# A change to a kernel

A Trainium2 kernel in raw Bass. Each change is traced through the code before it is run; then its result is given, and at the end why.

## The inputs

From the reference program:

~~~python
D_MODEL = 1024
BATCH = 1
SEQ = 512
DEPTH = 2
N_A_LAYERS = DEPTH // 2
N_B_LAYERS = DEPTH - N_A_LAYERS
SSM_EXPAND = 2
D_INNER = SSM_EXPAND * D_MODEL
SSM_HEAD_DIM = 64
SSM_HEADS = D_INNER // SSM_HEAD_DIM
SSM_GROUPS = 4
SSM_STATE = 128
CONV_WIDTH = 4
CHUNK = 256
CONV_DIM = D_INNER + 2 * SSM_GROUPS * SSM_STATE
SSM_IN_DIM = D_INNER + CONV_DIM + SSM_HEADS
MLA_HEADS = 16
QK_NOPE = 64
QK_ROPE = 32
V_HEAD = 64
Q_LORA = 384
KV_LORA = 256
ROPE_BASE = 10000.0
Q_BLOCK = 128
MLA_IN_DIM = Q_LORA + MLA_HEADS * V_HEAD
EPS = 1e-6
DEPTH_2 = 1
CHUNK_2 = 128
A_WIDTH = D_MODEL
A_HEADS = 8
A_HEAD_DIM = A_WIDTH // A_HEADS
B_WIDTH = D_MODEL
B_GROUPS = 16
B_GROUP_DIM = B_WIDTH // B_GROUPS
CONV_WIDTH_2 = 3
D_FF = ((8 * D_MODEL // 3 + 127) // 128) * 128
N_IN = 2 * A_WIDTH + 3 * B_WIDTH + 2 * D_MODEL
_drawn_inputs = setup_inputs
def setup_inputs(seed=0):
    out = dict(first_inputs(seed))
    for name, value in second_inputs(seed + 1).items():
        if name != "x":
            out[name + "_2"] = value
    return out
def setup_inputs(seed=0):
    import zlib
    import numpy as np
    out = dict(_drawn_inputs(seed))
    spreads = {}
    factors = {'g_pre': 3.906,
     'ssm_conv_b': 4.161,
     'ssm_g_out': 6.064,
     'kv_g_in': 8.0,
     'kv_g_latent': 8.0,
     'mla_g_q': 8.0,
     'g_final': 82.313,
     'sgu_norm_2': 100.375,
     'sgu_b_2': 92.041,
     'ffn2_norm_2': 20.116,
     'ssm_D': 2.926,
     'ffn1_norm_2': 8.0,
     'mix_norm_2': 3.879,
     'conv_w_2': 3.138,
     'w_proj_b_2': 3.172}
    for name, (base, spread) in spreads.items():
        noise = np.random.default_rng([zlib.crc32(name.encode()), seed]).standard_normal(out[name].shape)
        drawn = base * np.exp(spread * noise) if base else spread * noise
        out[name] = __import__('jax').numpy.asarray(drawn.astype(out[name].dtype))
    for name, factor in factors.items():
        out[name] = (out[name] * factor).astype(out[name].dtype)
    return out
~~~

## The kernel

This version passes the check below. Parts that the changes do not touch are left out, as marked.

~~~python
from collections import defaultdict
from contextlib import ExitStack
import numpy as np
import concourse.bass as bass
from concourse import mybir
F32 = mybir.dt.float32
F32R = mybir.dt.float32r
BF16 = mybir.dt.bfloat16
I32 = mybir.dt.int32
ACT = mybir.ActivationFunctionType
ALU = mybir.AluOpType
AX = mybir.AxisListType
D = 1024
S = 512
KT = D // 128
EPS = 1e-6
FT = 22
# ... lines 18 to 24 stand in the diff
PI = float(np.float32(np.pi)) - 2e-7
OFF = [0, 512, 896, 1152]
# ... lines 27 to 56 left out
def unit_order():
    seq = [("ssm_in", 40)]
# ... lines 59 to 70 left out
    for f in ("ffn1", "ffn2"):
# ... lines 72 to 74 left out
        if f == "ffn1":
# ... lines 76 to 81 left out
            seq += [("mix_out", n) for n in range(8)]
    return seq
def head_steps():
    out = [[("q", 0, 0), ("k", 0, 0), ("q", 0, 1)], [("q", 0, 2), ("k", 0, 1)]]
# ... lines 86 to 91 stand in the diff
        nonlocal no
        no += 1
# ... lines 94 to 120 left out
    def unit(n):
# ... lines 122 to 170 left out
    def next(self):
        self.n += 1
        return self.h, self.n
# ... lines 174 to 177 left out
    def up(self):
        self.n += 1
        return self.h
# ... lines 181 to 184 left out
    def wait_ge(self, sem, value):
        if self.met.get(sem.name, 0) < value:
            self.met[sem.name] = value
            self.engine.wait_ge(sem, value)
class Banks:
    def __init__(self):
        self.bank, self.full, self.empty, self.before, self.top = {}, {}, {}, {}, {}
    def place(self, key, bank, full, empty):
        self.bank[key], self.full[key], self.empty[key] = bank, full, empty
        self.before[key] = self.top.get(bank)
        self.top[bank] = key
class Ring:
    def __init__(self, ids):
        self.ids, self.at = ids, 0
    def next(self):
        b = self.ids[self.at % len(self.ids)]
        self.at += 1
        return b
class Squares:
    def __init__(self):
        self.slot, self.square, self.folded, self.gone = {}, {}, {}, {}
# ... lines 206 to 208 left out
        self.square[key] = self.n
# ... lines 210 to 215 left out
    def fold(self, key):
        self.folded[key] = len(self.folded) + 1
# ... lines 218 to 220 left out
def build_in(nc, dr, out, top):
    def sem(name):
        return top.enter_context(nc.semaphore(name))
    def sb(name, shape, dt=F32, stack=top, side="right"):
        return stack.enter_context(nc.sbuf_tensor(name, shape, dt, side=side))
    def low(name, shape, dt, stack):
        return sb(name, shape, dt, stack, "left")
    wr = [low(f"wr{i}", [128, 1024], F32R, top) for i in range(NS)]
    wl = [low(f"wl{i}", [128, 1024], F32R, top) for i in range(NS)]
    XR = low("XR", [128, KT, S], F32R, top)
    XL = low("XL", [128, KT, S], F32R, top)
    raw = [sb(f"raw{i}", [128, 1024]) for i in range(NR)]
    H = sb("H", [128, KT, S])
    SQ = [sb(f"SQ{i}", [128, S]) for i in range(2)]
    ACC = sb("ACC", [128, S])
    TB = sb("TB", [128, S])
    RS = sb("RS", [128, S])
# ... lines 238 to 243 left out
    SV, SS, RN, RQ, RT, RP, GV, GW, GN = [sb(n, [128, 4]) for n in ("SV", "SS", "RN", "RQ", "RT", "RP", "GV", "GW",
                                                                     "GN")]
    gain2 = sb("gain2", [128, KT])
    PB = [top.enter_context(nc.psum_tensor(f"pb{i}", [128, S], F32)) for i in range(8)]
    ph = ExitStack()
    YN = sb("YN", [128, 16, S], F32, ph)
    SZ = [sb(f"SZ{i}", [128, S], F32, ph) for i in range(2)]
    ph2 = ExitStack()
# ... lines 252 to 264 stand in the diff
    NCT = low("NCT", [128, 4, 32], F32, ph2)
    CMT = low("CMT", [128, 4, 32], F32, ph2)
    negA = low("negA", [128, 1], F32, ph2)
    prior = low("prior", [128, 1], F32, ph2)
# ... lines 269 to 273 left out
    CQ = low("CQ", [128, 2, 3, S], F32R, ph)
    CK = low("CK", [128, 2, 2, S], F32R, ph)
    KH = [low(f"KH{i}", [128, S], F32, ph) for i in range(4)]
    PT = [low(f"PT{i}", [128, 1280], F32, ph) for i in range(2)]
    PP = [low(f"PP{i}", [128, 1280], F32, ph) for i in range(3)]
# ... lines 279 to 281 left out
    TQ = low("TQ", [128, S], F32, ph)
    RK = low("RK", [128, S], F32, ph)
    TA = low("TA", [128, S], F32, ph)
    TS = low("TS", [128, S], F32, ph)
    OT = low("OT", [128, S], F32, ph)
    st4 = [low(f"st4{i}", [128, 4, 4], F32, ph) for i in range(3)]
    craw = [PP[0][:, 0:512], PP[0][:, 512:1024], PP[1][:, 0:512], PP[1][:, 512:1024], PP[2][:, 0:512]]
# ... lines 289 to 316 left out
    X, Kk, C = [SZ[1][:, 128 * i:128 * i + 128] for i in range(3)]
    def col(name, i=0):
        at = cols[name][0] + i
        return vec[:, at:at + 1]
    s_raw = [sem(f"s_raw{i}") for i in range(NR)]
    s_x = [sem(f"s_x{i}") for i in range(KT)]
    s_vec, s_pos, s_bias, s_ws, s_out = sem("s_vec"), sem("s_pos"), sem("s_bias"), sem("s_ws"), sem("s_out")
    s_hi, s_lo, s_unit = sem("s_hi"), sem("s_lo"), sem("s_unit")
    s_xhi, s_xlo = sem("s_xhi"), sem("s_xlo")
    s_res = sem("s_res")
    s_sq, s_fold, s_sums, s_sv = sem("s_sq"), sem("s_fold"), sem("s_sums"), sem("s_sv")
    s_groot, s_root, s_spread, s_rs, s_vroot = [sem("s_" + n) for n in ("groot", "root", "spread", "rs", "vroot")]
    s_const, s_warm = sem("s_const"), sem("s_warm")
# ... lines 330 to 337 left out
    s_zed, s_zsilu, s_zg, s_ynorm = sem("s_zed"), sem("s_zsilu"), sem("s_zg"), sem("s_ynorm")
    s_yhi, s_ylo = sem("s_yhi"), sem("s_ylo")
    s_rotarg, s_sin, s_rot = sem("s_rotarg"), sem("s_sin"), sem("s_rot")
    s_craw, s_kr, s_krope, s_ckhi, s_cklo = [sem("s_" + n) for n in ("craw", "kr", "krope", "ckhi", "cklo")]
    s_cqhi, s_cqlo = sem("s_cqhi"), sem("s_cqlo")
    s_rk, s_tq, s_sg, s_sgs, s_v, s_vt = sem("s_rk"), sem("s_tq"), sem("s_sg"), sem("s_sgs"), sem("s_v"), sem("s_vt")
# ... lines 344 to 346 left out
    s_val, s_ot, s_gain, s_mlo = sem("s_val"), sem("s_ot"), sem("s_gain"), sem("s_mlo")
    s_hn, s_ga, s_gs, s_up, s_hg, s_hhi, s_hlo = [sem("s_" + n) for n in ("hn", "ga", "gs", "up", "hg", "hhi", "hlo")]
    s_vg, s_vsq, s_vgn, s_ug, s_ugg = [sem("s_" + n) for n in ("vg", "vsq", "vgn", "ug", "ugg")]
    s_mt, s_g1, s_gu, s_yahi, s_yalo = [sem("s_" + n) for n in ("mt", "g1", "gu", "yahi", "yalo")]
    s_c1, s_mid, s_cwx, s_ybhi, s_yblo = [sem("s_" + n) for n in ("c1", "mid", "cwx", "ybhi", "yblo")]
    s_e, s_es, s_proj, s_mg, s_mghi, s_mglo = [sem("s_" + n) for n in ("e", "es", "proj", "mg", "mghi", "mglo")]
# ... lines 353 to 358 stand in the diff
    spreads = {n: i for i, n in enumerate(("x", "g0", "g1", "g2", "g3", "kv", "ck", "cq", "both", "first", "mix", "f2",
                                           "fin0", "fin1"))}
    sums_no = {n: i + 1 for i, n in enumerate(("x", "g0", "g1", "g2", "g3", "kv", "ck", "cq", "m1", "m2", "mx", "f2",
# ... lines 362 to 368 left out
    def whole(name, n):
        return s_unit, unit[name, n] + 1
    def tile_x(stage, t):
        return 8 * stage + t + 1
# ... lines 373 to 385 left out
    bk = Banks()
    ring, tring, cring = Ring([0, 1, 4, 5, 6, 7]), Ring([2, 3]), Ring([4, 5])
    for what, n, *more in steps:
        if what == "tile":
            if n == 33:
                ring, tring = Ring([0, 1]), Ring([2, 7])
# ... lines 392 to 420 left out
    for n in range(4):
        bk.place(("oa", n), 4 + n, whole("ssm_out_a", 7), (s_res, n + 1))
# ... lines 423 to 429 stand in the diff
        bk.place(("kd", n), n, whole("kv_down", 3), (s_craw, n + 1) if n < 2 else (s_kr, 1))
    bk.place("sum kv", 3, (s_sums, sums_no["kv"]), (s_sv, taken["kv"]))
    ring = Ring([4, 5, 6, 0, 1])
    for i, n in enumerate(MLA_ORDER):
        bk.place(("mi", n), ring.next(), whole("mla_in", n), (s_craw, 3 + n) if n < 3 else (s_sg, n - 2))
        if i == 0:
# ... lines 436 to 442 stand in the diff
        if i == 10:
            bk.place("spread cq", 3, (s_spread, spreads["cq"] + 1), (s_tq, 1))
    for hf in range(2):
# ... lines 446 to 453 stand in the diff
                bk.place(("q", g, i), ring.next(), (s_qp, 3 * g + i + 1), (s_qe, 2 * g + i + 1) if i < 2 else
# ... lines 455 to 462 stand in the diff
        if h < 16:
# ... lines 464 to 466 left out
        if h >= 2:
# ... lines 468 to 480 stand in the diff
            bk.place((name, up, t), ring.next(), whole(name + "_in", FT * up + t),
                     (s_up if up else s_ga, FT * f + t + 1))
            if f == 0 and j == 1:
                bk.place("sum m", 3, (s_sums, sums_no["m2"]), (s_sv, taken["m2"]))
# ... lines 485 to 494 left out
        if f == 1:
            for p in range(2):
                bk.place(("last", p), ring.next(), (s_last, p + 1), (s_res, 40 + p))
                b = 3 if p == 0 else ring.next()
                bk.place(("sum", p), b, (s_sums, sums_no[f"fin{p}"]), (s_sv, taken[f"fin{p}"]))
                bk.place(("spread", p), b, (s_spread, spreads[f"fin{p}"] + 1), (s_fin, 8 * p + 8))
# ... lines 501 to 512 stand in the diff
        if j >= 2:
            bk.place(("mt", j - 2), mring.next(), (s_mt, j - 1), (s_g1, j - 1))
    ring = Ring([0, 1, 2, 4, 5, 6, 7])
# ... lines 516 to 558 left out
    def _(e):
        w = Waits(e)
        n_unit = [0]
        def take(name, n):
            j = unit[name, n]
            assert j == n_unit[0]
            n_unit[0] += 1
            w.wait_ge(s_lo, j + 1)
            return wr[j % NS], wl[j % NS]
        def opened(key):
            old = bk.before[key]
            if old is not None:
                w.wait_ge(*bk.empty[old])
            return PB[bk.bank[key]]
        def three(o, r, l, xr, xl, first, last):
            e.matmul(o, r, xr, start=first, stop=False)
            e.matmul(o, r, xl, start=False, stop=False)
            return e.matmul(o, l, xr, start=False, stop=last)
# ... lines 577 to 635 left out
        def decays(q):
            w.wait_ge(s_chh, 1)
# ... lines 638 to 644 stand in the diff
            y = opened(("y", q))
# ... lines 646 to 652 left out
        def first_mixer():
# ... lines 654 to 673 left out
            for n in range(4):
                o = opened(("ob", n))
                for u in range(2):
# ... lines 677 to 681 left out
                    m.then_inc(s_unit, 1)
        def latents():
            for k in range(4):
                r, l = take("kv_down", k)
                for t in (2 * k, 2 * k + 1):
                    w.wait_ge(s_xlo, tile_x(1, t))
# ... lines 688 to 693 left out
                m.then_inc(s_unit, 1)
            def side(i):
                if i == 0:
# ... lines 697 to 703 stand in the diff
                if i == 10:
# ... lines 705 to 755 left out
        def turn_most(h):
            w.wait_ge(s_pwd, h + 1)
            w.wait_ge(s_pwa, h + 1)
            turn(opened(("pt", h, 0)), h, 0, 0).then_inc(s_turn, 1)
# ... lines 760 to 762 left out
        def turn_rest(h):
# ... lines 764 to 769 stand in the diff
                    h = 2 * j + p
                    w.wait_ge(s_pt, 3 * h + piece)
# ... lines 772 to 782 stand in the diff
                    scores(h)
                if h >= 2:
# ... lines 785 to 793 stand in the diff
                    w.wait_ge(s_xlo, tile_x(3, t))
                    c = slice(128 * t, 128 * t + 128)
                    m = three(o[:, :], r[:, c], l[:, c], XR[:, t, :], XL[:, t, :], t == 0, t == KT - 1)
                    if n == 7 and t < KT - 1:
                        m.then_inc(s_mlo, 1)
                m.then_inc(s_unit, 1)
# ... lines 800 to 860 left out
        def second_mixer():
            for hf in range(2):
                for k in range(4):
                    r, l = take("mix_v", 4 * hf + k)
                    for t in (2 * k, 2 * k + 1):
                        c = slice(512 * (t % 2), 512 * (t % 2) + 512)
                        if t == 6 and hf == 0:
                            sums("mx")
                        if t == 6 and hf == 1:
# ... lines 870 to 876 stand in the diff
                            m = e.matmul(o[:, :], XL[:, t, tk], r[:, c], start=False, stop=t == 7)
                    m.then_inc(s_unit, 1)
# ... lines 879 to 904 left out
        w.wait_ge(s_const, N_CONST)
# ... lines 906 to 913 left out
    def _(e):
        w = Waits(e)
        c = a_step
        n_hi = [0]
# ... lines 918 to 924 stand in the diff
            if j >= NS:
                w.wait_ge(s_unit, j - NS + 1)
            e.activation(wr[j % NS][:, 0:width(j)], raw[j % NR][:, 0:width(j)], ACT.Copy).then_inc(s_hi, 1)
        def square(key, src, gain=1.0):
            i = sq.slot.get(key)
            if i is None:
                e.activation(accs[key[0]][:, :], src, ACT.Square, scale=gain).then_inc(s_sq, 1)
                return
            if sq.gone[key] is not None:
                w.wait_ge(*sq_gone(sq.gone[key]))
            e.activation(SQ[i][:, :], src, ACT.Square, scale=gain).then_inc(s_sq, 1)
        def x_hi(t, src, gain):
            if gain is None:
                e.activation(XR[:, t, :], src, ACT.Copy).then_inc(s_xhi, 1)
            else:
                e.activation(XR[:, t, :], src, ACT.Copy, scale=gain).then_inc(s_xhi, 1)
        def gate(what, n):
# ... lines 942 to 948 left out
            elif what == "zgate":
                w.wait_ge(s_zg, n + 1)
# ... lines 951 to 953 left out
        def side(what, *m):
            if what == "prior":
                w.wait_ge(s_cm, 1)
                e.activation(HQ[:, :], CM[:, :], ACT.Copy).then_inc(s_hq, 1)
                w.wait_ge(s_hq, 1)
                for q in range(4):
# ... lines 960 to 965 stand in the diff
                w.wait_ge(*bk.full["decay", h])
# ... lines 967 to 979 left out
                e.activation(diag, diag, ACT.Exp, scale=-1.0).then_inc(s_ll, 1)
        def y_hi(t):
            w.wait_ge(s_ynorm, t + 1)
            e.activation(YR[:, t, :], YN[:, t, :], ACT.Copy).then_inc(s_yhi, 1)
        def after_residual(stage, n, session, st, gain):
            w.wait_ge(s_res, 8 * stage + n + 1)
            square((session, n), H[:, n, :])
# ... lines 987 to 996 stand in the diff
                        side(*x)
                elif what == "dt":
                    w.wait_ge(s_dtabs, 1)
                    e.activation(T1[:, :], T1[:, :], ACT.Exp, scale=-1.0).then_inc(s_dtexp, 1)
                elif what == "zed":
                    i = n % 2
                    w.wait_ge(s_zed, n + 1)
# ... lines 1004 to 1009 stand in the diff
                    y_hi(n)
            for k in range(8):
                hi()
                if k == 0:
                    for x in last_gates:
                        gate(*x)
# ... lines 1016 to 1036 stand in the diff
                        x_hi(i, H[:, i, :], col("g_pre1", i))
            w.wait_ge(*whole("kv_down", 3))
            for t in range(6, KT):
                x_hi(t, H[:, t, :], col("g_pre1", t))
            for i, n in enumerate(MLA_ORDER):
                hi()
                if i == 0:
# ... lines 1044 to 1056 stand in the diff
            for hf in range(2):
                hi()
                for i in range(4):
                    w.wait_ge(*bk.full["v", hf, i])
                    w.wait_ge(s_groot, 5)
                    e.activation(VT[:, i, 512 * hf:512 * hf + 512], PB[bk.bank["v", hf, i]][:, :], ACT.Copy,
                                 scale=RT[:, i:i + 1]).then_inc(s_vt, 1)
        def turned(h, piece, b, c0, c1):
# ... lines 1065 to 1067 left out
            e.activation(PT[h % 2][:, c0:c1], PB[b][:, 0:c1 - c0], ACT.Copy).then_inc(s_pt, 1)
        def attention():
            hi()
            hi()
            for h in range(18):
# ... lines 1073 to 1083 left out
                if h < 16:
# ... lines 1085 to 1087 left out
                        w.wait_ge(s_turn, 3 * (h - 3) + 3)
                    for i, b, at in ((3, 2, 0), (2, 3, 0), (0, 3, 384), (1, 4, 0)):
# ... lines 1090 to 1112 stand in the diff
            for j in range(2 * FT):
                hi()
                for i in ffn_turn(f, j):
# ... lines 1116 to 1119 left out
                    else:
                        w.wait_ge(s_hg, FT * f + t + 1)
                        e.activation(HRS[f][:, t, :], UPS[f][t % 2][:, :], ACT.Copy).then_inc(s_hhi, 1)
            for c in range(KT):
                for n in range(3):
                    hi()
                if f == 0 or c < KT - 1:
# ... lines 1127 to 1143 stand in the diff
                    w.wait_ge(s_gu, j - 1)
                    e.activation(YA[:, 0, j - 2, :], G1[i][:, :], ACT.Copy).then_inc(s_yahi, 1)
                if j < 8:
                    w.wait_ge(s_ug, j + 1)
                    e.activation(UG[:, j, :], UG[:, j, :], ACT.Gelu_apprx_tanh).then_inc(s_ugg, 1)
            for j in range(8):
# ... lines 1150 to 1152 left out
                e.activation(YB[:, 0, j, :], CW[j % 2][:, :], ACT.Copy).then_inc(s_ybhi, 1)
# ... lines 1154 to 1184 left out
        for p in range(2):
            tk = slice(256 * p, 256 * p + 256)
            w.wait_ge(s_res, 40 + p)
            e.activation(TB[:, tk], H[:, 7, tk], ACT.Square).then_inc(s_lastsq, 1)
        for n in range(1, KT, 2):
            w.wait_ge(s_fin, 8 + n + 1)
            e.dma_start(out[n][:, 256:512], H[:, n, 256:512]).then_inc(s_out, 16)
    @block.vector
    def _(e):
# ... lines 1194 to 1196 left out
        def lo():
            j = n_lo[0]
# ... lines 1199 to 1209 stand in the diff
            e.tensor_tensor(wl[j % NS][:, 0:width(j)], raw[j % NR][:, 0:width(j)],
                            wr[j % NS][:, 0:width(j)].bitcast(F32), ALU.subtract).then_inc(s_lo, 1)
        def fold(*key):
            w.wait_ge(s_sq, sq.square[key])
            acc = accs[key[0]]
            if key[1] > 1:
                w.wait_ge(s_fold, sq.folded[key[0], key[1] - 1])
            i = sq.slot[key]
            e.tensor_tensor(acc[:, :], acc[:, :], SQ[i][:, :], ALU.add).then_inc(s_fold, 1)
        def x_lo(st, t, src, gain):
            w.wait_ge(s_xhi, tile_x(st, t))
            r = XR[:, t, :].bitcast(F32)
            if gain is None:
                e.tensor_tensor(XL[:, t, :], src, r, ALU.subtract).then_inc(s_xlo, 1)
            else:
                e.scalar_tensor_tensor(out=XL[:, t, :], in0=src, scalar=gain, in1=r, op0=ALU.mult,
                                       op1=ALU.subtract).then_inc(s_xlo, 1)
        def then(sem_, last):
            return sem_ if last else c.up()
        def newton(dst, done, k=slice(0, 4)):
# ... lines 1230 to 1353 left out
        def residual(stage, n, key, half=False):
            w.wait_ge(*bk.full[key])
            o = PB[bk.bank[key]]
            if half:
                e.scalar_tensor_tensor(out=H[:, n, :], in0=o[:, :], scalar=0.5, in1=H[:, n, :], op0=ALU.mult,
                                       op1=ALU.add).then_inc(s_res, 1)
            else:
                e.tensor_tensor(H[:, n, :], H[:, n, :], o[:, :], ALU.add).then_inc(s_res, 1)
        def after_residual(n, session, st, gain):
            if n >= 2:
                fold(session, n - 1)
            if gain is not None:
                x_lo(st, n, H[:, n, :], col(gain, n))
# ... lines 1367 to 1400 left out
        def first_mixer():
            for what, n, *more in steps:
# ... lines 1403 to 1434 left out
                elif what == "ysplit":
                    w.wait_ge(*whole("ssm_in", 14))
                    y_lo(n)
            for k in range(8):
# ... lines 1439 to 1441 left out
                lo()
                for t in (2 * k, 2 * k + 1):
                    if t + 2 < 16:
# ... lines 1445 to 1465 stand in the diff
                        x_lo(2, i, H[:, i, :], col("g_pre1", i))
                    root("kv")
            for t in range(6, KT):
                x_lo(2, t, H[:, t, :], col("g_pre1", t))
            for i, n in enumerate(MLA_ORDER):
                lo()
                if i == 0:
                    row_scale("kv")
                    w.wait_ge(s_rs, 2)
                    w.wait_ge(*whole("kv_down", 3))
                    for t in range(2):
                        e.tensor_tensor(craw[t], PB[t][:, :], RS[:, :], ALU.mult).then_inc(s_craw, 1)
                        w.wait_ge(s_ckhi, t + 1)
# ... lines 1479 to 1497 stand in the diff
                    w.wait_ge(c.h, c.n)
                    for k in range(1, 4):
# ... lines 1500 to 1506 stand in the diff
                    sum_of("cq", 384)
                if i == 10:
# ... lines 1509 to 1512 left out
                    e.tensor_copy(TS[96:128, :], PB[3][96:128, :]).then_inc(s_tq, 1)
                o = PB[bk.bank["mi", n]]
                w.wait_ge(*bk.full["mi", n])
                if n < 3:
                    e.tensor_tensor(craw[2 + n], o[:, :], RS[:, :], ALU.mult).then_inc(s_craw, 1)
                    w.wait_ge(s_cqhi, n + 1)
                    e.scalar_tensor_tensor(out=CQ[:, 1, n, :], in0=craw[2 + n], scalar=col("g_q", n),
                                           in1=CQ[:, 0, n, :].bitcast(F32), op0=ALU.mult,
                                           op1=ALU.subtract).then_inc(s_cqlo, 1)
# ... lines 1522 to 1558 left out
        def attention():
            project(-1)
            for h in range(18):
# ... lines 1562 to 1576 left out
                if 1 <= h <= 16:
                    pp, sm = PP[(h - 1) % 3], st4[(h - 1) % 3]
                    p = pp[:, POFF[3]:POFF[3] + 512]
                    w.wait_ge(s_tot, h)
# ... lines 1581 to 1586 stand in the diff
                    w.wait_ge(s_sgs, 8)
                    e.tensor_tensor(OT[:, :], PB[7][:, :], SG[:, j, :], ALU.mult).then_inc(s_ot, 1)
                    x_lo(3, j, OT[:, :], None)
# ... lines 1590 to 1606 stand in the diff
                fold("m2", 7)
            if f == 0 and j == 1:
                w.wait_ge(s_sums, sums_no["m2"])
# ... lines 1610 to 1613 left out
                e.tensor_tensor(RP[:, :], RN[:, :], RN[:, :], ALU.mult).then_inc(c.up(), 1)
                w.wait_ge(c.h, c.n)
                e.tensor_tensor(RP[:, :], RP[:, :], PB[3][:, 4:8], ALU.mult).then_inc(s_sv, 1)
                w.wait_ge(s_sv, taken["m2"])
# ... lines 1618 to 1627 left out
                    e.scalar_tensor_tensor(out=H[:, n, :], in0=H[:, n, :], scalar=col("g_final", n), in1=PB[3][:, :],
                                           op0=ALU.mult, op1=ALU.mult).then_inc(s_hn, 1)
# ... lines 1630 to 1661 left out
        def second_mixer():
            for hf in range(2):
                for k in range(4):
                    lo()
                    if k == 0 and hf == 0:
                        fold("mx", 7)
                    if k == 3 and hf == 0:
# ... lines 1669 to 1674 stand in the diff
            e.tensor_scalar(SV[:, :], vr[:, :], 1.0 / D, EPS, ALU.mult, ALU.add).then_inc(c.up(), 1)
# ... lines 1676 to 1678 left out
            for i in range(4):
# ... lines 1680 to 1686 stand in the diff
                    o = PB[bk.bank["mt", k]]
# ... lines 1688 to 1800 left out
    def _(e):
        w = Waits(e)
        c = g_step
        e.memset(ident[:, :], 0.0).then_inc(s_const, 1)
        e.memset(ones[:, :], 1.0).then_inc(s_const, 1)
        e.memset(tri[:, :], 1.0).then_inc(s_const, 1)
        e.memset(identb[:, :], 0.0).then_inc(s_const, 1)
# ... lines 1808 to 1814 stand in the diff
                        pattern=[[-1, 128]], channel_multiplier=1).then_inc(s_const, 1)
        e.affine_select(out=tri[:, :], in_=tri[:, :], compare_op=ALU.is_ge, fill=0.0, base=0, pattern=[[1, S]],
# ... lines 1817 to 1830 stand in the diff
            w.wait_ge(c.h, c.n)
# ... lines 1832 to 1847 left out
        for key, dst in (("g0", GN), ("g1", GN), ("g2", GN), ("g3", GN), ("ck", RT), ("cq", GN)):
# ... lines 1849 to 1853 left out
            for i in range(3):
# ... lines 1855 to 1857 left out
                w.wait_ge(c.h, c.n)
# ... lines 1859 to 1865 stand in the diff
                            wr[j % NS][:, 0:width(j)].bitcast(F32), ALU.subtract).then_inc(s_lo, 1)
# ... lines 1867 to 1888 left out
    up = z["kv_w_up"].reshape(256, 16, 128)
# ... lines 1890 to 1900 left out
    f["mla_out"] = lhs_tiles(z["mla_w_out"][0], np.arange(1024))
# ... lines 1902 to 1914 left out
    def fold(a):
        return a.reshape(-1, 128).T
# ... lines 1917 to 1934 left out
    dr = {}
    for n, a in f.items():
        dt = I32 if n == "positions" else F32
        dr[n] = nc.dram_tensor("in_" + n, a.shape, dt, kind="ExternalInput").ap()
    out = nc.dram_tensor("out_0", (8, 128, 512), F32, kind="ExternalOutput").ap()
    for n in ("ffn1_out", "ffn2_out"):
        dr[n] = Units(dr[n])
# ... lines 1942 to 1957 left out
~~~

## The check

Each version is built for the chip and then run in the instruction-level simulator with its race detector on. The run must end, and the outputs must be finite and agree with the reference within bounds. A version can fail by a data race, a semaphore race, a deadlock, NaN or inf, wrong values, a read of memory that it has not written, or a refusal by the build. The simulator fills memory that was never written with NaN and refuses most reads of bytes that still belong to an earlier tile.

## Change 1, to the kernel above

~~~diff
--- before.py
+++ after.py
@@ -18,7 +18,7 @@
 NR = 4
 NS = 3
 AHEAD = NS - 1
-N_CONST = 16
+N_CONST = 17
 BIG = -3.0e38
 SCALE = 96 ** -0.5
 MAGIC = 12582912.0
@@ -86,6 +86,9 @@
     for g in (1, 2, 3):
         out += [[("q", g, 0), ("k", g, 0)], [("q", g, 1)], [("q", g, 2)], [("k", g, 1)]]
     return out + [[], [], []]
+OUT_PARTS = {13: [(0, 0), (0, 1)], 14: [(0, 2), (0, 3), (0, 4)], 15: [(0, 5), (1, 0), (1, 1)],
+             16: [(1, 2), (1, 3), (1, 4), (1, 5)], 17: [(0, 6), (1, 6)],
+             18: [(2, 0), (2, 1), (2, 2), (2, 3), (0, 7), (1, 7), (2, 4), (2, 5), (2, 6), (2, 7)]}
 def ssm_steps():
     steps, due, gates, no = [], [], [], 0
     def tile(n):
@@ -252,13 +255,13 @@
     LL = [low(f"LL{i}", [128, 2, 1664], F32, ph2) for i in range(2)]
     BC = low("BC", [128, 2, S], F32, ph2)
     tri = low("tri", [128, S], F32, ph2)
-    pick = low("pick", [64, 32], F32R, ph2)
+    pick = low("pick", [128, 32], F32R, ph2)
     before = low("before", [128, 128], F32, ph2)
     U = [low(f"U{i}", [128, S + 3], F32, ph2) for i in range(2)]
     CV = [low(f"CV{i}", [128, S], F32, ph2) for i in range(2)]
     XD = low("XD", [128, 4, 4, 128], F32, ph2)
     CB = [low(f"CB{i}", [128, 1280], F32, ph2) for i in range(2)]
-    CH = low("CH", [64, S], F32R, ph2)
+    CH = low("CH", [128, S], F32R, ph2)
     HQ = low("HQ", [128, 128], F32R, ph2)
     DT, T1, T2, T3, CM = [low(n, [128, 128], F32, ph2) for n in ("DT", "T1", "T2", "T3", "CM")]
     DTT = low("DTT", [128, 4, 32], F32, ph2)
@@ -353,6 +356,8 @@
     s_last, s_lastsq, s_fin = sem("s_last"), sem("s_lastsq"), sem("s_fin")
     seq = unit_order()
     unit = {name: i for i, name in enumerate(seq)}
+    POOL_LO = range(unit["qa", 0], unit["qb", 3] + 1)
+    DVE_HI = range(unit["qa", 0], unit["mla_out", 1] + 1)
     steps, last_gates, tail = ssm_steps()
     convs = [x[1] for x in steps if x[0] == "conv"]
     conv_no = {n: i for i, n in enumerate(convs)}
@@ -423,7 +428,7 @@
     bk.place("spread g2", 2, (s_spread, spreads["g2"] + 1), (s_ynorm, 12))
     bk.place("sum g3", 3, (s_sums, sums_no["g3"]), (s_sv, taken["g3"]))
     bk.place("spread g3", 2, (s_spread, spreads["g3"] + 1), (s_ynorm, 16))
-    ring = Ring([0, 1, 2])
+    ring = Ring([0, 1, 2, 4])
     for n in range(4):
         bk.place(("ob", n), ring.next(), whole("ssm_out_b", 2 * n + 1), (s_res, 5 + n))
     for n in range(3):
@@ -436,7 +441,7 @@
             bk.place("spread kv", 3, (s_spread, spreads["kv"] + 1), (s_rs, 2))
         if i == 2:
             bk.place("sum ck", 7, (s_sums, sums_no["ck"]), (s_sv, taken["ck"]))
-        if i == 4:
+        if i == 5:
             bk.place("spread ck", 7, (s_spread, spreads["ck"] + 1), (s_rk, 1))
         if i == 8:
             bk.place("sum cq", 3, (s_sums, sums_no["cq"]), (s_sv, taken["cq"]))
@@ -446,8 +451,11 @@
         for i in range(4):
             bk.place(("v", hf, i), ring.next(), (s_v, 3 * hf + i + 1) if i < 3 else whole("ukv_v", hf),
                      (s_vt, 4 * hf + i + 1))
-    ring = Ring([0, 1])
     pieces = head_steps()
+    def place_parts(h):
+        for n, t in OUT_PARTS.get(h, ()):
+            if t == 0:
+                bk.place(("mo", n), (0, 1, 2)[n], whole("mla_out", n), (s_res, 8 + n + 1))
     def place_project(h):
         for kind, g, i in pieces[h + 1]:
             if kind == "q":
@@ -455,8 +463,12 @@
                          (s_qt, 4 * g + 4))
             else:
                 bk.place(("k", g, i), ring.next(), whole(("qa", "qb")[i], g), (s_kh, 4 * g + 2 * i + 2))
+    ring = Ring([7, 1, 0])
     place_project(-1)
+    ring = Ring([0, 1])
     for h in range(18):
+        if h == 17:
+            place_parts(h)
         if h >= 2:
             bk.place(("pt", h - 2, 0), 5, (s_turn, 3 * h - 5), (s_pt, 3 * h - 5))
             bk.place(("pt", h - 2, 1), 6, (s_turn, 3 * h - 4), (s_pt, 3 * h - 4))
@@ -468,13 +480,16 @@
             bk.place(("pt", h - 2, 2), 5, (s_turn, 3 * h - 3), (s_pt, 3 * h - 3))
         if h < 16:
             place_project(h)
+        if h < 17:
+            place_parts(h)
         if h >= 3 and h % 2 == 1:
             bk.place(("o", h // 2 - 1), 7, (s_val, h // 2), (s_ot, h // 2))
-    ring = Ring([0, 1, 2, 4, 5, 6])
-    for n in range(8):
+    place_parts(18)
+    ring = Ring([4, 5, 6, 1, 2])
+    for n in range(3, 8):
         bk.place(("mo", n), ring.next(), whole("mla_out", n), (s_res, 8 + n + 1))
     def place_ffn(f):
-        ring = Ring([0, 1, 2, 4, 5, 6, 7])
+        ring = Ring([0, 1, 2, 4, 5, 6, 7] if f == 0 else [1, 2, 4, 5, 6, 7, 0])
         name = f"ffn{f + 1}"
         for j in range(2 * FT):
             up, t = j % 2, j // 2
@@ -501,12 +516,13 @@
     place_ffn(0)
     for hf in range(2):
         for i in range(4):
-            bk.place(("vg", hf, i), 4 + i, whole("mix_v", 4 * hf + 3), (s_vg, 4 * hf + i + 1))
+            bk.place(("vg", hf, i), ((4, 5, 6, 7), (0, 1, 2, 4))[hf][i], whole("mix_v", 4 * hf + 3),
+                     (s_vg, 4 * hf + i + 1))
         if hf == 0:
             bk.place("sum mx", 3, (s_sums, sums_no["mx"]), (s_sv, taken["mx"]))
         else:
             bk.place("spread mix", 3, (s_spread, spreads["mix"] + 1), (s_rs, 4))
-    ring, mring = Ring([0, 1, 2]), Ring([4, 5, 6, 7])
+    ring, mring = Ring([5, 6, 7]), Ring([0, 1, 2, 4])
     for j in range(10):
         if j < 8:
             bk.place(("ug", j), ring.next(), whole("mix_in", j), (s_ug, j + 1))
@@ -638,7 +654,7 @@
             w.wait_ge(s_chl, 1)
             for h in (2 * q, 2 * q + 1):
                 o = opened(("decay", h))
-                e.matmul(o[:, :], pick[:, h:h + 1].to_broadcast([64, 128]), CH[:, :], start=True,
+                e.matmul(o[:, :], pick[:, h:h + 1].to_broadcast([128, 128]), CH[:, :], start=True,
                          stop=True).then_inc(s_dec, 1)
         def heads(q):
             j = q % 4
@@ -697,7 +713,7 @@
                     spread("kv")
                 if i == 2:
                     sums("ck")
-                if i == 4:
+                if i == 5:
                     spread("ck")
                 if i == 8:
                     sums("cq")
@@ -764,6 +780,7 @@
             turn(opened(("pt", h, 2)), h, 2, 0).then_inc(s_turn, 1)
         def values(j):
             o = opened(("o", j))
+            w.wait_ge(s_vt, 8)
             for k, piece in ((0, 1), (1, 2), (3, 2), (2, 3)):
                 n = S - 128 * k
                 for p in range(2):
@@ -772,11 +789,24 @@
                     m = e.matmul(o[64 * p:64 * p + 64, 128 * k:S], VT[:, k, 64 * h:64 * h + 64],
                                  PT[p][:, TOFF[k]:TOFF[k] + n], start=k == 0, stop=k == 2)
             m.then_inc(s_val, 1)
+        out_weights = {}
+        def out_parts(h):
+            for n, t in OUT_PARTS.get(h, ()):
+                if t == 0:
+                    opened(("mo", n))
+                    out_weights[n] = take("mla_out", n)
+                o, (r, l) = PB[bk.bank["mo", n]], out_weights[n]
+                w.wait_ge(s_xlo, tile_x(3, t))
+                c = slice(128 * t, 128 * t + 128)
+                m = three(o[:, :], r[:, c], l[:, c], XR[:, t, :], XL[:, t, :], t == 0, t == KT - 1)
+                if t == KT - 1:
+                    m.then_inc(s_unit, 1)
         def attention():
             w.wait_ge(s_cqlo, 3)
-            w.wait_ge(s_vt, 8)
             project(-1)
             for h in range(18):
+                if h == 17:
+                    out_parts(h)
                 if h >= 2:
                     turn_most(h - 2)
                 if h < 16:
@@ -785,9 +815,12 @@
                     turn_rest(h - 2)
                 if h < 16:
                     project(h)
+                if h < 17:
+                    out_parts(h)
                 if h >= 3 and h % 2 == 1:
                     values(h // 2 - 1)
-            for n in range(8):
+            out_parts(18)
+            for n in range(3, 8):
                 o = opened(("mo", n))
                 r, l = take("mla_out", n)
                 for t in range(KT):
@@ -870,7 +903,7 @@
                             spread("mix")
                         w.wait_ge(s_xlo, tile_x(5, t))
                         for i in range(4):
-                            o = opened(("vg", hf, i)) if t == 0 else PB[4 + i]
+                            o = opened(("vg", hf, i)) if t == 0 else PB[bk.bank["vg", hf, i]]
                             tk = slice(128 * i, 128 * i + 128)
                             e.matmul(o[:, :], XR[:, t, tk], r[:, c], start=t == 0, stop=False)
                             e.matmul(o[:, :], XR[:, t, tk], l[:, c], start=False, stop=False)
@@ -918,7 +951,7 @@
         def hi():
             j = n_hi[0]
             n_hi[0] += 1
-            if j >= len(seq) or seq[j][0] in ("qa", "qb"):
+            if j >= len(seq) or j in DVE_HI:
                 return
             w.wait_ge(s_hi, j)
             w.wait_ge(s_raw[j % NR], 16 * (j // NR + 1))
@@ -960,6 +993,8 @@
                     o = e.activation(CH[0:32, 128 * q:128 * q + 128], HQ[32 * q:32 * q + 32, :].bitcast(F32), ACT.Copy)
                 o.then_inc(s_chh, 1)
         def decays(q):
+            if q:
+                hi()
             for h in (2 * q, 2 * q + 1):
                 v = LL[q % 2][:, h % 2, :]
                 o = PB[bk.bank["decay", h]]
@@ -987,10 +1022,12 @@
             if gain is not None:
                 x_hi(n, H[:, n, :], col(gain, n))
         def first_mixer():
+            done = False
             for what, n, *more in steps:
                 if what == "tile":
-                    if n != 40:
+                    if n != 40 and not done:
                         hi()
+                    done = False
                     for x in more[0]:
                         gate(*x)
                     for x in more[1]:
@@ -1004,6 +1041,7 @@
                     e.activation(SZ[i][:, :], SZ[i][:, :], ACT.Silu).then_inc(s_zsilu, 1)
                 elif what == "decay":
                     decays(n)
+                    done = n > 0
                 elif what == "ysplit":
                     w.wait_ge(*whole("ssm_in", 14))
                     w.wait_ge(s_zed, 15)
@@ -1016,21 +1054,25 @@
                 for t in (2 * k, 2 * k + 1):
                     if t + 2 < 16:
                         y_hi(t + 2)
-            for n in range(4):
-                after_residual(0, n, "kv", 1, "kv_g_in")
-            w.wait_ge(s_zg, 16)
-            e.dma_start(X.bitcast(I32), dr["positions"]).then_inc(s_pos, 16)
             for u in range(8):
                 hi()
-                if u == 4:
+                if u < 2:
+                    after_residual(0, 2 * u, "kv", 1, "kv_g_in")
+                    after_residual(0, 2 * u + 1, "kv", 1, "kv_g_in")
+                if u == 2:
+                    w.wait_ge(s_zg, 16)
+                    e.dma_start(X.bitcast(I32), dr["positions"]).then_inc(s_pos, 16)
+                if u == 6:
                     w.wait_ge(s_rotarg, 1)
                     e.activation(X, X, ACT.Sin)
                     e.activation(C, C, ACT.Sin).then_inc(s_sin, 1)
-                if u % 2 == 1:
-                    after_residual(0, 4 + u // 2, "kv", 1, "kv_g_in")
+                if u >= 3 and u % 2 == 1:
+                    after_residual(0, 3 + u // 2, "kv", 1, "kv_g_in")
         def latents():
             for k in range(4):
                 hi()
+                if k == 0:
+                    after_residual(0, 7, "kv", 1, "kv_g_in")
                 if k == 3:
                     for i in range(6):
                         w.wait_ge(*whole("kv_down", i // 2))
@@ -1044,13 +1086,13 @@
                     for t in range(2):
                         w.wait_ge(s_craw, t + 1)
                         w.wait_ge(s_rot, 1)
+                        e.activation(CK[:, 0, t, :], craw[t], ACT.Copy, scale=col("kv_g_latent", t)).then_inc(s_ckhi, 1)
                         square(("ck", t), craw[t])
-                        e.activation(CK[:, 0, t, :], craw[t], ACT.Copy, scale=col("kv_g_latent", t)).then_inc(s_ckhi, 1)
                 if n < 3:
                     w.wait_ge(s_craw, 3 + n)
+                    e.activation(CQ[:, 0, n, :], craw[2 + n], ACT.Copy, scale=col("g_q", n)).then_inc(s_cqhi, 1)
                     w.wait_ge(s_sums, sums_no["ck"])
                     square(("cq", n), craw[2 + n])
-                    e.activation(CQ[:, 0, n, :], craw[2 + n], ACT.Copy, scale=col("g_q", n)).then_inc(s_cqhi, 1)
                 else:
                     w.wait_ge(s_sg, n - 2)
                     e.activation(SG[:, n - 3, :], SG[:, n - 3, :], ACT.Silu).then_inc(s_sgs, 1)
@@ -1090,23 +1132,27 @@
                         n = 128 * (i + 1)
                         e.activation(pp[:, POFF[i]:POFF[i] + n], PB[b][:, at:at + n], ACT.Exp, bias=sm[:, 1, i:i + 1],
                                      scale=SCALE, accum_out=sm[:, 2, i:i + 1]).then_inc(s_exp, 1)
-                if h < 11 and h % 4 in (1, 2):
+                if h < 11 and h % 4 in (1, 2) or h == 13:
                     hi()
                 if h >= 2 and h % 2 == 1:
                     j = h // 2 - 1
                     w.wait_ge(s_ot, j + 1)
                     x_hi(j, OT[:, :], None)
             w.wait_ge(s_gain, 1)
-            for n in range(8):
+            for n in range(6):
                 hi()
-                if n == 7:
-                    for t in range(7):
-                        w.wait_ge(s_mlo, t + 1)
-                        x_hi(t, H[:, t, :], gain2[:, t:t + 1])
                 w.wait_ge(s_res, 8 + n + 1)
-                if n == 7:
-                    w.wait_ge(*whole("mla_out", 7))
-                    x_hi(n, H[:, n, :], gain2[:, n:n + 1])
+                square(("m1", n), H[:, n, :])
+                square(("m2", n), H[:, n, :], col("g_final", n))
+            hi()
+            w.wait_ge(s_res, 15)
+            for t in range(7):
+                w.wait_ge(s_mlo, t + 1)
+                x_hi(t, H[:, t, :], gain2[:, t:t + 1])
+            w.wait_ge(s_res, 16)
+            w.wait_ge(*whole("mla_out", 7))
+            x_hi(7, H[:, 7, :], gain2[:, 7:8])
+            for n in (6, 7):
                 square(("m1", n), H[:, n, :])
                 square(("m2", n), H[:, n, :], col("g_final", n))
         def ffn(f, gain):
@@ -1127,17 +1173,18 @@
                     after_residual(2 * f + 2, c, ("mx", "fin")[f], 5, gain)
         def second_mixer():
             for hf in range(2):
-                for k in range(4):
+                for k in range(4 + hf):
                     hi()
                 for i in range(4):
                     part = VG[:, i, 512 * hf:512 * hf + 512]
                     w.wait_ge(*bk.full["vg", hf, i])
                     w.wait_ge(*rooted["mx"])
-                    e.activation(part, PB[4 + i][:, :], ACT.Gelu_apprx_tanh, scale=RN[:, i:i + 1]).then_inc(s_vg, 1)
+                    e.activation(part, PB[bk.bank["vg", hf, i]][:, :], ACT.Gelu_apprx_tanh,
+                                 scale=RN[:, i:i + 1]).then_inc(s_vg, 1)
                     w.wait_ge(s_vg, 4 * hf + i + 1)
                     e.activation(SQ[i % 2][:, :], part, ACT.Square, accum_out=vs[:, i, hf:hf + 1]).then_inc(s_vsq, 1)
             for j in range(10):
-                if j < 8:
+                if 1 <= j < 8:
                     hi()
                 if j >= 2:
                     i = (j - 2) % 3
@@ -1199,11 +1246,12 @@
             n_lo[0] += 1
             if j >= len(seq):
                 return
-            if seq[j][0] in ("qa", "qb"):
+            if j in DVE_HI:
                 w.wait_ge(s_hi, j)
                 w.wait_ge(s_raw[j % NR], 16 * (j // NR + 1))
                 w.wait_ge(s_unit, j - NS + 1)
                 e.tensor_copy(wr[j % NS][:, 0:width(j)], raw[j % NR][:, 0:width(j)]).then_inc(s_hi, 1)
+            if j in POOL_LO:
                 return
             w.wait_ge(s_lo, j)
             w.wait_ge(s_hi, j + 1)
@@ -1445,21 +1493,29 @@
                         y_lo(t + 2)
                     for x in tail.get(t, ()):
                         side(*x)
-            for n in range(4):
-                residual(0, n, ("oa", n))
-                after_residual(n, "kv", 1, "kv_g_in")
             pieces = rotary()
             for u in range(8):
+                if u < 2:
+                    residual(0, 2 * u, ("oa", 2 * u))
+                    residual(0, 2 * u + 1, ("oa", 2 * u + 1))
                 lo()
-                next(pieces, None)
-                if u % 2 == 1:
-                    n = 4 + u // 2
+                if u < 2:
+                    after_residual(2 * u, "kv", 1, "kv_g_in")
+                    after_residual(2 * u + 1, "kv", 1, "kv_g_in")
+                else:
+                    next(pieces, None)
+                if u >= 3 and u % 2 == 1:
+                    n = 3 + u // 2
                     residual(0, n, ("ob", n - 4))
                     after_residual(n, "kv", 1, "kv_g_in")
         def latents():
             for k in range(4):
+                if k == 0:
+                    residual(0, 7, ("ob", 3))
                 lo()
                 if k == 0:
+                    after_residual(7, "kv", 1, "kv_g_in")
+                if k == 1:
                     fold("kv", 7)
                 if k == 3:
                     for i in range(6):
@@ -1479,19 +1535,21 @@
                         e.scalar_tensor_tensor(out=CK[:, 1, t, :], in0=craw[t], scalar=col("kv_g_latent", t),
                                                in1=CK[:, 0, t, :].bitcast(F32), op0=ALU.mult,
                                                op1=ALU.subtract).then_inc(s_cklo, 1)
+                if i == 1:
                     fold("ck", 1)
                     w.wait_ge(s_rot, 1)
-                    e.tensor_tensor(TQ[64:128, :], TB[64:128, :], RS[64:128, :], ALU.mult).then_inc(c.up(), 1)
-                    w.wait_ge(c.h, c.n)
+                    e.tensor_tensor(TQ[64:128, :], TB[64:128, :], RS[64:128, :], ALU.mult)
                     e.tensor_copy(TA[64:96, :], TB[96:128, :])
                     e.tensor_copy(TA[96:128, :], TB[64:96, :]).then_inc(c.up(), 1)
+                if i == 2:
                     w.wait_ge(c.h, c.n)
-                    e.tensor_tensor(TS[64:128, :], TA[64:128, :], RS[64:128, :], ALU.mult)
+                    e.tensor_tensor(TS[64:128, :], TA[64:128, :], RS[64:128, :], ALU.mult).then_inc(c.up(), 1)
                     e.tensor_tensor(KH[0][64:96, :], PB[2][64:96, :], TQ[64:96, :], ALU.mult)
-                    e.tensor_tensor(OT[64:96, :], PB[2][96:128, :], TQ[96:128, :], ALU.mult).then_inc(c.up(), 1)
+                    e.tensor_tensor(OT[64:96, :], PB[2][96:128, :], TQ[96:128, :], ALU.mult)
                     w.wait_ge(c.h, c.n)
                     e.tensor_tensor(KH[0][96:128, :], PB[2][64:96, :], TS[64:96, :], ALU.mult)
                     e.tensor_tensor(OT[96:128, :], PB[2][96:128, :], TS[96:128, :], ALU.mult).then_inc(s_kr, 1)
+                if i == 3:
                     w.wait_ge(s_kr, 1)
                     e.tensor_tensor(KH[0][64:96, :], KH[0][64:96, :], OT[64:96, :], ALU.add)
                     e.tensor_tensor(KH[0][96:128, :], KH[0][96:128, :], OT[96:128, :], ALU.subtract).then_inc(c.up(), 1)
@@ -1500,7 +1558,7 @@
                         e.tensor_copy(KH[k][64:128, :], KH[0][64:128, :]).then_inc(s_krope, 1)
                 if i == 2:
                     sum_of("ck", 256)
-                if i == 4:
+                if i == 5:
                     w.wait_ge(*bk.full["spread ck"])
                     e.tensor_copy(RK[:, :], PB[7][:, :]).then_inc(s_rk, 1)
                 if i == 8:
@@ -1581,6 +1639,8 @@
                     e.tensor_scalar(p, p, sm[:, 3, 3:4], None, ALU.mult).then_inc(s_pwd, 1)
                 if h < 16:
                     project(h)
+                if h == 13:
+                    lo()
                 if h >= 2 and h % 2 == 1:
                     j = h // 2 - 1
                     w.wait_ge(*bk.full["o", j])
@@ -1590,17 +1650,19 @@
             a, b = cols["g_final"][0], cols["ffn1_norm"][0]
             e.tensor_tensor(gain2[:, :], vec[:, a:a + KT], vec[:, b:b + KT], ALU.mult).then_inc(s_gain, 1)
             w.wait_ge(s_gain, 1)
-            for n in range(8):
+            for n in range(7):
+                residual(1, n, ("mo", n))
                 lo()
-                if n == 7:
-                    for t in range(7):
-                        x_lo(4, t, H[:, t, :], gain2[:, t:t + 1])
-                residual(1, n, ("mo", n))
-                if n == 7:
-                    x_lo(4, n, H[:, n, :], gain2[:, n:n + 1])
-                if n >= 2:
+                if 2 <= n < 6:
                     fold("m1", n - 1)
                     fold("m2", n - 1)
+            for t in range(8):
+                if t == 6:
+                    residual(1, 7, ("mo", 7))
+                x_lo(4, t, H[:, t, :], gain2[:, t:t + 1])
+            for n in (5, 6):
+                fold("m1", n)
+                fold("m2", n)
         def ffn_side(f, j):
             if f == 0 and j == 0:
                 fold("m1", 7)
@@ -1669,6 +1731,7 @@
                         root("mx")
                     if k == 3 and hf == 1:
                         row_scale("mix")
+            lo()
             w.wait_ge(s_vsq, 8)
             e.tensor_tensor(vr[:, :], vs[:, :, 0], vs[:, :, 1], ALU.add).then_inc(c.up(), 1)
             w.wait_ge(c.h, c.n)
@@ -1680,7 +1743,7 @@
                 m = e.tensor_scalar(VG[:, i, :], VG[:, i, :], RT[:, i:i + 1], None, ALU.mult)
             m.then_inc(s_vgn, 1)
             for j in range(10):
-                if j < 8:
+                if 1 <= j < 8:
                     lo()
                 if j >= 2:
                     k = j - 2
@@ -1808,7 +1871,8 @@
         e.memset(before[:, :], 0.0).then_inc(s_const, 1)
         e.memset(mneg[:, :], 0.0).then_inc(s_const, 1)
         e.memset(pick[:, :].bitcast(F32), 0.0).then_inc(s_const, 1)
-        w.wait_ge(s_const, 7)
+        e.memset(CH[:, :].bitcast(F32), 0.0).then_inc(s_const, 1)
+        w.wait_ge(s_const, 8)
         e.affine_select(out=ident[:, :], in_=ident[:, :], compare_op=ALU.not_equal, fill=1.0, base=0,
                         pattern=[[-1, 128]], channel_multiplier=1).then_inc(s_const, 1)
         e.affine_select(out=identb[:, :], in_=identb[:, :], compare_op=ALU.not_equal, fill=1.0, base=0,
@@ -1817,14 +1881,14 @@
                         channel_multiplier=-1).then_inc(s_const, 1)
         for i, d in enumerate((32, 64, 96)):
             if i:
-                w.wait_ge(s_const, 10 + i)
+                w.wait_ge(s_const, 11 + i)
             e.affine_select(out=before[:, :], in_=before[:, :], compare_op=ALU.not_equal, fill=1.0, base=-d,
                             pattern=[[1, 128]], channel_multiplier=-1).then_inc(s_const, 1)
         e.affine_select(out=mneg[:, :], in_=mneg[:, :], compare_op=ALU.is_ge, fill=BIG, base=0, pattern=[[-1, 128]],
                         channel_multiplier=1).then_inc(s_const, 1)
         e.affine_select(out=pick[:, :], in_=pick[:, :].bitcast(F32), compare_op=ALU.not_equal, fill=1.0, base=0,
                         pattern=[[-1, 32]], channel_multiplier=1).then_inc(s_const, 1)
-        w.wait_ge(s_const, 15)
+        w.wait_ge(s_const, 16)
         e.affine_select(out=pick[:, :], in_=pick[:, :].bitcast(F32), compare_op=ALU.not_equal, fill=1.0, base=-32,
                         pattern=[[-1, 32]], channel_multiplier=1).then_inc(s_const, 1)
         def mul(o, a, b):
@@ -1859,7 +1923,7 @@
                 e.tensor_scalar(GW[:, :], GW[:, :], -0.5, 1.5, ALU.mult, ALU.add).then_inc(c.up(), 1)
                 w.wait_ge(c.h, c.n)
                 e.tensor_tensor(dst[:, :], dst[:, :], GW[:, :], ALU.mult).then_inc(s_groot if i == 2 else c.up(), 1)
-        for j in range(unit["qa", 0], unit["qb", 3] + 1):
+        for j in POOL_LO:
             w.wait_ge(s_lo, j)
             w.wait_ge(s_hi, j + 1)
             e.tensor_tensor(wl[j % NS][:, 0:width(j)], raw[j % NR][:, 0:width(j)],
~~~

### Trace

1. Hunks in order.
   - `N_CONST` goes 16→17.
   - `OUT_PARTS` is new and splits mla_out 0..2 into tile parts.
   - `pick` and `CH` go from 64 to 128 partitions.
   - `POOL_LO` and `DVE_HI` are new.
   - "ob" gets a fourth bank, 4.
   - "spread ck" moves from i 4 to 5 (placement, PE, DVE).
   - `project(-1)` uses Ring([7, 1, 0]).
   - "mo" 0..2 sit in banks 0, 1, 2 and 3..7 in [4,5,6,1,2]. The ffn2, "vg", "ug" and "mt" rings change.
   - The decay matmul contracts over 128 rows, and `s_vt` 8 moves into `values`.
   - `hi()` and `lo()` calls are moved in first_mixer, attention and second_mixer.
   - Residuals move into the u loop and latents k=0, rotary gets 6 `next` calls, the key-rope arithmetic spreads over i=1,2,3, and the m1/m2 squares and folds are reordered.
   - `CH` gets a memset, with later `s_const` waits shifted by 1.

2. Constants. The memsets are ident, ones, tri, identb, before, mneg, pick and CH, which is 8, so `w.wait_ge(s_const, 8)` fits. ident, identb and tri bring 11. The `before` selects are numbers 12, 13, 14, with waits 11+1=12 and 11+2=13. mneg is 15, the first pick is 16 with wait 16, the second is 17. This equals N_CONST.

3. Do rows 64..127 hold defined data? `pick` is memset over 128 rows. base 0 fills p=j<32, and base -32 fills p=32+j≤63, so rows 64..127 stay 0. The same rows of `CH` come from the new memset, and PE waits `w.wait_ge(s_const, N_CONST)`. 0 times 0 adds nothing. ACT writes CH after `s_cm`, a product of far later PE work. Bytes per partition do not grow.

4. Weight split for mla_out 0 and 1. Let Q be the index of qa 0, with 8 qa/qb units. DVE at Q+8 waits `s_hi` Q+8 and `s_unit` Q+6, copies, raises `s_hi`, then falls past `if j in POOL_LO` and subtracts with `s_lo` Q+8 and `s_hi` Q+9. Pool covers Q..Q+7 only. The unit order after qb is not printed; the sequence is taken to continue with mla_out.

5. Call counts. ACT attention had 2+6 calls and then 8, and has 2+6+1 and then 6+1: both 16. DVE gains one at h=13 and has 7 after instead of 8. second_mixer: +1 and −1 on both engines. The call at h=13 is j=Q+10, whose wait j-NS+1 = Q+8 means units through qb 3. `head_steps` puts ("k",3,1) at index 13, hence project(12), before PE's h=13. No cycle.

6. Partial outputs. `x_lo(3, j)` runs at h=2j+3. Parts at 13 need t≤1 (h=5), 14 needs t=4 (h=11), 15 needs t=5 (h=13), 17 needs t=6 (h=15), 18 needs t=7 (h=17). All are earlier. Unit 0 is taken at 13, 1 at 15, 2 at 18, and increments come as (0,7), (1,7), (2,7), which is the order `s_unit` needs. mla_out 2's weights use slot (Q+10)%3, the slot of Q+7, already free.

7. Do open groups in banks 0 and 1 get hit? After project(12) the q/k ring places nothing, since the pieces are empty. Scores use 2,3,4, pt uses 5,6, o uses 7. The zero region is one bank, so the other `start=True` matmuls leave the partial sums. mo 2 enters bank 2 only after all scores. mo 6 reuses 1 and mo 7 reuses 2 through `opened`, waiting residuals 1 and 2. ffn1's first bank 0 waits mo 0's `s_res` 9.

8. Tail of attention. DVE n=5: residual, lo, fold 4, and ACT's n=5 squares need that fold after their hi. DVE n=6: residual, then lo with ACT's seventh hi. ACT waits `s_res` 15, which is 8+7. `x_hi` t waits `s_mlo` t+1 for t<7. DVE reaches residual 7 at t=6, before needing xhi 7. Squares 6 then need fold 5, which DVE issues after its t loop, and squares 7 need fold 6. The chain advances.

9. ob and kv. ob 3 in bank 4 waits oa 0 (`s_res` 1). Residual 7 moves to k=0 on DVE before lo, and ACT's matching square comes after its k=0 hi. fold kv 7 at k=1 needs only that square. mi's first bank 4 now waits `s_res` 8.

10. Rope arithmetic. At i=1 TQ and two TA copies end in one increment. At i=2 the wait covers them, TS is counted, and the second wait covers TS before the products that read it. The KH/OT writes are followed by `s_kr`, waited at i=3. On VectorE, a strict FIFO queue by the Trainium skill's PSUM page, the later counted instruction stands behind the earlier ones. Bank 2 stays held until `s_kr`.

11. Is there a cycle at i=0? ACT for n<3 now issues the CQ copy, then waits the ck sums. Those sums need `fold("ck", 1)`, now on DVE at i=1 behind `lo()`, and that lo needs ACT's i=1 hi. If MLA_ORDER[0] were below 3, ACT would wait at i=0 for ever. MLA_ORDER is not printed. Its use as a named order and the cq sum only at i=8 speak for a gate unit first. With n≥3 at i=0 ACT goes on to hi at i=1, then CQ copy, then waits; DVE passes lo and folds. Open but not shown to fail.

12. Rotary. Old calls before ACT's Sin at u=4 were 0..4, five. Now they are 2..6, five, with Sin at u=6. Calls after fall from three to one. The generator's length is not printed, so a missing last piece would leave `s_rot` unraised.

13. Decays and mixer banks. The early hi in `decays(q)` waits units already before the next tile; `done` drops that tile's hi. The step list is partly unprinted. vg hf 1 in 0,1,2,4 with ACT and PE both reading `bk.bank`, and ug in 5,6,7 wait their predecessors. `project(-1)` in bank 7 also goes through `opened`, and the moved `s_vt` wait still stands before VT is read.

14. Weighing. The printed counts, banks and waits close. The remaining hazards are hangs that depend on MLA_ORDER, the rotary length and the step list. The riskiest new access is the long-open mo 0 in bank 0, closed by the empty q/k pieces after project(12) and `opened`. The forecast is a pass, with deadlock as the alternative.

Verdict before the run: it passes the check (chance of passing: 68 in 100).

### Result

The version passed the check. It also gave the right result on a Trainium2 chip.

## Why change 1 passed

A near version deadlocked:

~~~text
DeadlockException: Deadlock detected!
simulate(): machine quiescent with 61 timeline(s) still parked — deadlock:
  core 0 I-10491: parked on SemWait { wait: SyncWait { sync_type: semaphore, id: 171, ant_name: Some("s_rotarg"), wait_mode: sem_ge_imm, wait_value: Some(1), wait_reg: None }, receive_overhead_ns: 8 }
  core 0 I-13174: parked on SemWait { wait: SyncWait { sync_type: semaphore, id: 117, ant_name: Some("s_hi"), wait_mode: sem_ge_imm, wait_value: Some(57), wait_reg: None }, receive_overhead_ns: 7 }
[cut]
~~~

From that version to this one:

~~~diff
--- before.py
+++ after.py
@@ -1063,5 +1063,5 @@
                     w.wait_ge(s_zg, 16)
                     e.dma_start(X.bitcast(I32), dr["positions"]).then_inc(s_pos, 16)
-                if u == 4:
+                if u == 6:
                     w.wait_ge(s_rotarg, 1)
                     e.activation(X, X, ACT.Sin)
~~~

The rotary handshake could break most easily. In the changed u loop DVE calls `next(pieces, None)` only from u=2. ACT therefore asks for `w.wait_ge(s_rotarg, 1)` under `if u == 6:`. By then DVE can have made calls at u=2 to 6, five in all, as the old loop had at u=0 to 4 before its wait at u=4.

The near version kept `if u == 4:`. ACT parks there (I-10491, `s_rotarg` 1) before its `hi()` of u=5. DVE gets through u=4, its third call, then its `lo()` at u=5 waits `w.wait_ge(s_hi, j + 1)`. I-13174, parked on `s_hi` 57, is likely that wait, with j=56. DVE then makes no fourth call, and neither engine can move.

The rule comes from the code: both queues run in order, and each `lo()` of a unit outside `DVE_HI` needs ACT's matching `hi()`. A wait placed between two such `hi()` calls may therefore ask only for what DVE issues before the `lo()` that matches the second. The body of `rotary()` is not printed. The two runs bound the raising piece: it comes after the third call and no later than the fifth.

The trace in hindsight. The forecast was right. Step 12 decided it: it counted five calls before the wait in both versions, though it did not work out the cycle that an earlier wait would make. 

The result settles step 12's doubt about the last piece and step 11's about `MLA_ORDER`, since the run ends with right values. It also settles step 13's doubt about the partly printed step list. Steps 4, 11, 12 and 13 rested on left-out lines: the unit order after qb, the first entry of `MLA_ORDER`, the generator's length and the steps. Step 14 named the open group in bank 0 as the riskiest access, but the near run broke on the rotary wait.

To carry over. When a change shifts where one engine makes its calls inside a loop paced by a second handshake, count the calls issued before the other engine's wait in old and new order. Then check that the wait does not precede a `hi()` that the missing calls need.
